# Start-up of the first layer norm: halved load of the first token tile, and the gain row broadcast through the tensor engine

A Trainium2 kernel in raw Bass, reviewed for correctness before it was run.

## The reference

~~~python
import jax, jax.numpy as jnp
from jax import lax
import numpy as np
D_MODEL = 1024
BATCH = 1
SEQ = 256
DEPTH = 2
N_DENSE = (DEPTH + 1) // 2
N_MOE = DEPTH // 2
MLA_HEADS = 8
MLA_NOPE = 64
MLA_ROPE = 32
MLA_QK = MLA_NOPE + MLA_ROPE
MLA_V = 64
MLA_Q_RANK = D_MODEL // 4
MLA_KV_RANK = D_MODEL // 4
ROPE_BASE = 10000.0
Q_BLOCK = 128
GLA_HEADS = 4
GLA_DK = 64
GLA_DV = 128
GLA_GATE_RANK = 16
GLA_TAU = 16.0
GLA_CHUNK = 16
POOL_WINDOWS = (2, 4, 8, 16)
POOL_GROUP = 128
POOL_WIDTH = 4 * POOL_GROUP
N_BRANCH = 3
BRANCH_WIDTH = 512
D_FF = 2816
N_EXPERTS = 8
TOP_K = 2
D_EXPERT = 1408
EPS = 1e-6
IN_SPLITS = (MLA_Q_RANK, MLA_KV_RANK, MLA_ROPE,
             GLA_HEADS * GLA_DK, GLA_HEADS * GLA_DK, GLA_HEADS * GLA_DV, GLA_GATE_RANK, GLA_HEADS * GLA_DV,
             POOL_WIDTH, N_BRANCH * D_MODEL)
D_IN = sum(IN_SPLITS)
kernel_name = 'hybrid_mla_gla_pool_gated_moe'
def rms_norm(x, g):
    xf = x.astype(jnp.float32)
    y = xf * lax.rsqrt(jnp.mean(xf * xf, axis=-1, keepdims=True) + EPS)
    return (y * g.astype(jnp.float32)).astype(x.dtype)
def rope(x, positions):
    half = x.shape[-1] // 2
    inv_freq = ROPE_BASE ** (-jnp.arange(half, dtype=jnp.float32) / half)
    ang = positions.astype(jnp.float32)[..., None] * inv_freq
    cos = jnp.cos(ang)[:, :, None, :]
    sin = jnp.sin(ang)[:, :, None, :]
    xf = x.astype(jnp.float32)
    x1, x2 = xf[..., :half], xf[..., half:]
    return jnp.concatenate([x1 * cos - x2 * sin, x2 * cos + x1 * sin], axis=-1).astype(x.dtype)
def causal_block_attention(q, k, v):
    B, S, H, Dq = q.shape
    nb = S // Q_BLOCK
    scale = Dq ** -0.5
    key_pos = jnp.arange(S)
    q_blocks = q.reshape(B, nb, Q_BLOCK, H, Dq).transpose(1, 0, 2, 3, 4)
    def one_block(args):
        i, qb = args
        s = jnp.einsum('bqhd,bkhd->bhqk', qb, k, preferred_element_type=jnp.float32) * scale
        q_pos = i * Q_BLOCK + jnp.arange(Q_BLOCK)
        s = jnp.where(key_pos[None, :] <= q_pos[:, None], s, -jnp.inf)
        p = jax.nn.softmax(s, axis=-1).astype(v.dtype)
        return jnp.einsum('bhqk,bkhv->bqhv', p, v)
    o = lax.map(one_block, (jnp.arange(nb), q_blocks))
    return o.transpose(1, 0, 2, 3, 4).reshape(B, S, H, v.shape[-1])
def mla_branch(c_q, c_kv, k_rope, positions, g_cq, w_uq, g_ckv, w_ukv, g_qk_q, g_qk_k):
    B, S, _ = c_q.shape
    q = (rms_norm(c_q, g_cq) @ w_uq).reshape(B, S, MLA_HEADS, MLA_QK)
    kv = (rms_norm(c_kv, g_ckv) @ w_ukv).reshape(B, S, MLA_HEADS, MLA_NOPE + MLA_V)
    k_nope, v = kv[..., :MLA_NOPE], kv[..., MLA_NOPE:]
    k_r = jnp.broadcast_to(k_rope[:, :, None, :], (B, S, MLA_HEADS, MLA_ROPE))
    k = jnp.concatenate([k_nope, k_r], axis=-1)
    q = rms_norm(q, g_qk_q)
    k = rms_norm(k, g_qk_k)
    q = jnp.concatenate([q[..., :MLA_NOPE], rope(q[..., MLA_NOPE:], positions)], axis=-1)
    k = jnp.concatenate([k[..., :MLA_NOPE], rope(k[..., MLA_NOPE:], positions)], axis=-1)
    o = causal_block_attention(q, k, v)
    return o.reshape(B, S, MLA_HEADS * MLA_V)
def gla_branch(q, k, v, gate_lr, out_gate, w_gate_up, b_gate, g_out):
    B, S, _ = q.shape
    N, C, H = S // GLA_CHUNK, GLA_CHUNK, GLA_HEADS
    f32 = jnp.float32
    log_a = jax.nn.log_sigmoid((gate_lr @ w_gate_up + b_gate).astype(f32)) / GLA_TAU
    qc = q.astype(f32).reshape(B, N, C, H, GLA_DK) * (GLA_DK ** -0.5)
    kc = k.astype(f32).reshape(B, N, C, H, GLA_DK)
    vc = v.astype(f32).reshape(B, N, C, H, GLA_DV)
    bc = jnp.cumsum(log_a.reshape(B, N, C, H, GLA_DK), axis=2)
    causal = jnp.tril(jnp.ones((C, C), dtype=bool))[None, None, :, :, None, None]
    diff = bc[:, :, :, None] - bc[:, :, None, :]
    decay = jnp.exp(jnp.where(causal, diff, -jnp.inf))
    attn = jnp.einsum('bnijhd,bnjhd->bnhij', qc[:, :, :, None] * decay, kc)
    o_intra = jnp.einsum('bnhij,bnjhv->bnihv', attn, vc)
    b_last = bc[:, :, -1]
    q_dec = qc * jnp.exp(bc)
    k_dec = kc * jnp.exp(b_last[:, :, None] - bc)
    a_last = jnp.exp(b_last)
    def step(state, xs):
        qd, kd, vv, al = xs
        o = jnp.einsum('bihd,bhdv->bihv', qd, state)
        state = al[..., None] * state + jnp.einsum('bjhd,bjhv->bhdv', kd, vv)
        return state, o
    xs = (jnp.moveaxis(q_dec, 1, 0), jnp.moveaxis(k_dec, 1, 0), jnp.moveaxis(vc, 1, 0), jnp.moveaxis(a_last, 1, 0))
    state0 = jnp.zeros((B, H, GLA_DK, GLA_DV), f32)
    _, o_inter = lax.scan(step, state0, xs)
    o = o_intra + jnp.moveaxis(o_inter, 0, 1)
    o = rms_norm(o.reshape(B, S, H, GLA_DV), g_out).astype(q.dtype)
    o = o * jax.nn.silu(out_gate.reshape(B, S, H, GLA_DV))
    return o.reshape(B, S, H * GLA_DV)
def pool_branch(u, w_pool, pool_scale):
    B, S, _ = u.shape
    uf = u.astype(jnp.float32).reshape(B, S, len(POOL_WINDOWS), POOL_GROUP)
    cs = jnp.cumsum(uf, axis=1)
    t1 = jnp.arange(1, S + 1, dtype=jnp.float32)
    outs = []
    for gi, w in enumerate(POOL_WINDOWS):
        c = cs[:, :, gi]
        c_shift = jnp.pad(c, ((0, 0), (w, 0), (0, 0)))[:, :S]
        mean = (c - c_shift) / jnp.minimum(t1, w)[None, :, None]
        outs.append(mean - uf[:, :, gi])
    pooled = jnp.stack(outs, axis=2).astype(u.dtype)
    y = jnp.einsum('bsgc,gcd->bsgd', pooled, w_pool).reshape(B, S, POOL_WIDTH)
    return y * pool_scale
def swiglu(h, w_gate, w_up, w_down):
    return (jax.nn.silu(h @ w_gate) * (h @ w_up)) @ w_down
def moe_ffn(h, w_router, w_e_gate, w_e_up, w_e_down):
    logits = jnp.einsum('bsd,de->bse', h, w_router, preferred_element_type=jnp.float32)
    top_vals, top_idx = lax.top_k(logits, TOP_K)
    top_w = jax.nn.softmax(top_vals, axis=-1)
    combine = jnp.sum(jax.nn.one_hot(top_idx, N_EXPERTS, dtype=jnp.float32) * top_w[..., None], axis=-2)
    combine = combine.astype(h.dtype)
    y = jnp.zeros_like(h)
    for e in range(N_EXPERTS):
        y = y + combine[..., e:e + 1] * swiglu(h, w_e_gate[e], w_e_up[e], w_e_down[e])
    return y
def setup_inputs(seed: int = 0) -> dict:
    key = jax.random.key(seed)
    ks = jax.random.split(key, 32)
    f32 = jnp.float32
    def w(k, shape, fan_in):
        return jax.random.normal(k, shape, f32) * fan_in ** -0.5
    def gain(k, shape):
        return 1.0 + 0.05 * jax.random.normal(k, shape, f32)
    x = jax.random.normal(ks[0], (BATCH, SEQ, D_MODEL), f32)
    offset = jax.random.randint(ks[1], (BATCH, 1), 0, 1024, dtype=jnp.int32)
    positions = jnp.arange(SEQ, dtype=jnp.int32)[None, :] + offset
    return {
        'x': x,
        'positions': positions,
        'g_mix': gain(ks[2], (DEPTH, D_MODEL)),
        'w_in': w(ks[3], (DEPTH, D_MODEL, D_IN), D_MODEL),
        'g_cq': gain(ks[4], (DEPTH, MLA_Q_RANK)),
        'w_uq': w(ks[5], (DEPTH, MLA_Q_RANK, MLA_HEADS * MLA_QK), MLA_Q_RANK),
        'g_ckv': gain(ks[6], (DEPTH, MLA_KV_RANK)),
        'w_ukv': w(ks[7], (DEPTH, MLA_KV_RANK, MLA_HEADS * (MLA_NOPE + MLA_V)), MLA_KV_RANK),
        'g_qk_q': gain(ks[8], (DEPTH, MLA_QK)),
        'g_qk_k': gain(ks[9], (DEPTH, MLA_QK)),
        'w_gla_gate_up': w(ks[10], (DEPTH, GLA_GATE_RANK, GLA_HEADS * GLA_DK), GLA_GATE_RANK),
        'b_gla_gate': 0.1 * jax.random.normal(ks[11], (DEPTH, GLA_HEADS * GLA_DK), f32),
        'g_gla_out': gain(ks[12], (DEPTH, GLA_DV)),
        'w_pool': w(ks[13], (DEPTH, len(POOL_WINDOWS), POOL_GROUP, POOL_GROUP), POOL_GROUP),
        'pool_scale': gain(ks[14], (DEPTH, POOL_WIDTH)),
        'w_branch': w(ks[15], (DEPTH, N_BRANCH, BRANCH_WIDTH, D_MODEL), BRANCH_WIDTH),
        'w_out': w(ks[16], (DEPTH, D_MODEL, D_MODEL), D_MODEL),
        'g_ffn': gain(ks[17], (DEPTH, D_MODEL)),
        'w_ffn_gate': w(ks[18], (N_DENSE, D_MODEL, D_FF), D_MODEL),
        'w_ffn_up': w(ks[19], (N_DENSE, D_MODEL, D_FF), D_MODEL),
        'w_ffn_down': w(ks[20], (N_DENSE, D_FF, D_MODEL), D_FF),
        'w_router': w(ks[21], (N_MOE, D_MODEL, N_EXPERTS), D_MODEL),
        'w_exp_gate': w(ks[22], (N_MOE, N_EXPERTS, D_MODEL, D_EXPERT), D_MODEL),
        'w_exp_up': w(ks[23], (N_MOE, N_EXPERTS, D_MODEL, D_EXPERT), D_MODEL),
        'w_exp_down': w(ks[24], (N_MOE, N_EXPERTS, D_EXPERT, D_MODEL), D_EXPERT),
    }
def reference(x, positions, g_mix, w_in, g_cq, w_uq, g_ckv, w_ukv, g_qk_q, g_qk_k, w_gla_gate_up, b_gla_gate,
              g_gla_out, w_pool, pool_scale, w_branch, w_out, g_ffn, w_ffn_gate, w_ffn_up, w_ffn_down,
              w_router, w_exp_gate, w_exp_up, w_exp_down):
    B, S, _ = x.shape
    split_points = np.cumsum(IN_SPLITS)[:-1].tolist()
    for layer in range(DEPTH):
        h = rms_norm(x, g_mix[layer])
        proj = h @ w_in[layer]
        (c_q, c_kv, k_rope, gla_q, gla_k, gla_v, gla_lr, gla_og, u_pool, gate_logits) = jnp.split(proj, split_points, axis=-1)
        y_a = mla_branch(c_q, c_kv, k_rope, positions, g_cq[layer], w_uq[layer], g_ckv[layer], w_ukv[layer],
                         g_qk_q[layer], g_qk_k[layer])
        y_b = gla_branch(gla_q, gla_k, gla_v, gla_lr, gla_og, w_gla_gate_up[layer], b_gla_gate[layer], g_gla_out[layer])
        y_c = pool_branch(u_pool, w_pool[layer], pool_scale[layer])
        ys = jnp.stack([y_a, y_b, y_c], axis=2)
        y_d = jnp.einsum('bsnc,ncd->bsnd', ys, w_branch[layer])
        gates = jax.nn.sigmoid(gate_logits.astype(jnp.float32).reshape(B, S, N_BRANCH, D_MODEL)).astype(x.dtype)
        merged = jnp.sum(gates * y_d, axis=2)
        x = x + merged @ w_out[layer]
        h = rms_norm(x, g_ffn[layer])
        i = layer // 2
        if layer % 2 == 0:
            x = x + swiglu(h, w_ffn_gate[i], w_ffn_up[i], w_ffn_down[i])
        else:
            x = x + moe_ffn(h, w_router[i], w_exp_gate[i], w_exp_up[i], w_exp_down[i])
    return x
_drawn_inputs = setup_inputs
def setup_inputs(seed=0):
    import zlib
    import numpy as np
    out = dict(_drawn_inputs(seed))
    spreads = {}
    factors = {'g_cq': 3.548, 'g_ckv': 2.795, 'g_qk_q': 4.46, 'g_qk_k': 4.525}
    for name, (base, spread) in spreads.items():
        noise = np.random.default_rng([zlib.crc32(name.encode()), seed]).standard_normal(out[name].shape)
        drawn = base * np.exp(spread * noise) if base else spread * noise
        out[name] = __import__('jax').numpy.asarray(drawn.astype(out[name].dtype))
    for name, factor in factors.items():
        out[name] = (out[name] * factor).astype(out[name].dtype)
    return out
~~~

## The kernel before

This version passed the check below.

Parts that the change does not touch are left out, as marked.

~~~python
import concourse.bass as bass
from concourse import mybir
from contextlib import ExitStack
import numpy as np
D, T, DEPTH, P = 1024, 256, 2, 128
KD = D // P
TT = T // P
H, NOPE, ROPE, DV = 8, 64, 32, 64
QK = NOPE + ROPE
HALF = ROPE // 2
RANK = D // 4
KR = RANK // P
GH, GDK, GDV, GRANK, GC = 4, 64, 128, 16, 16
TAU = 16.0
LEVELS = 8
WINDOWS = (2, 4, 8, 16)
NG = len(WINDOWS)
NBR, BW = 3, 512
KB = BW // P
DFF, NE, DE = 2816, 8, 1408
EPS = 1e-6
ROPE_BASE = 10000.0
BIG = 1024.0
NEG = -1e30
C_Q, C_KV, C_KR = 0, RANK, 2 * RANK
C_GQ = C_KR + ROPE
C_GK = C_GQ + GH * GDK
C_GV = C_GK + GH * GDK
C_LR = C_GV + GH * GDV
C_OG = C_LR + GRANK
C_U = C_OG + GH * GDV
C_G = C_U + NG * P
UF = DE
FT = UF // P
GROUPS = [(0, 3), (3, 3), (6, 3), (9, 2)]
UNIT_LOADS = ["G0", "U0", "G1", "U1", "D0", "G2", "U2", "D1", "G3", "U3", "D2", "D3"]
NDENSE = DFF // UF
CAP = 96
PASSES = -(-T // CAP)
HALVES = 2 * len(UNIT_LOADS)
NSPLIT, ESPLIT = 3, 4
HALF_OF = {f"{c}{g}": 2 * UNIT_LOADS.index(f"{c}{g}") for c in "GUD" for g in range(len(GROUPS))}
DENSE_AFTER = {HALF_OF[f"U{g}"] + 1: [("gu", g)] for g in range(4)}
EXPERT_AFTER = {3: [("gu", 0), ("scatter", 0)], 4: [("scatter", 1)], 6: [("tr", 0)], 7: [("gu", 1)], 11: [("tr", 1)], 13: [("gu", 2)],
                17: [("tr", 2)], 19: [("gu", 3)], 20: [("tr", 3)]}
BATCHES = [(0, 2), (2, 3), (5, 3)]
BATCH_IN = {1: 1, 3: 2}
BATCH_AFTER = {j: k for k, j in enumerate((7, 8, 9, 10, 13, 14, 15, 16))}
TSLOTS = 5
LOGIT_BANKS = (6, 7)
EARLY, EARLY_PAIRS = 4, 3
LEAD_ZEROS = (3, 3, 2)
DB = 4
COLUMN_ORDER = (0, 2, 1, 3)
# ... lines 55 to 85 left out
AUX, AUX_USES = place_aux()
# ... lines 87 to 89 left out
SLOT, NSLOT = 3072, 4
GB = P * max(n for _, n in GROUPS)
MB = 256
PIECES = 4
PARAMS = [("g_mix", DEPTH * KD), ("g_ffn", DEPTH * KD), ("g_cq", DEPTH * KR), ("g_ckv", DEPTH * KR),
          ("b_gla_gate", DEPTH * 2), ("g_gla_out", DEPTH), ("pool_scale", DEPTH * NG),
          ("g_qk_q", DEPTH), ("g_qk_k", DEPTH)]
PCOL, NPAR = {}, 0
# ... lines 98 to 100 left out
LOADS = (["va", "vb", "cq", "ckv", "gq", "gk", "uq", "oga", "ukv", "ogb", "ua", "ub"]
         + [f"g{i}" for i in range(5)] + ["pool"] + [f"g{i}" for i in range(5, 12)]
         + ["br00", "br01", "br20", "br21", "br10", "br11"] + ["out0", "out2", "out1", "out3"])
NL = len(LOADS)
LAST_USE = {"uq": "q11", "ukv": "kv11", "pool": "pl1"}
W_IN = {"va": (C_GV, 256), "vb": (C_GV + 256, 272), "cq": (C_Q, 256), "ckv": (C_KV, 288), "gq": (C_GQ, 256), "gk": (C_GK, 256),
        "oga": (C_OG, 256), "ogb": (C_OG + 256, 256), "ua": (C_U, 256), "ub": (C_U + 256, 256)}
GATE_LOADS = [f"g{i}" for i in range(12)]
BRANCH_LOADS = [f"br{n}{hf}" for n in (0, 2, 1) for hf in range(2)]
OUT_LOADS = [f"out{m}" for m in (0, 2, 1, 3)]
SPLIT = list(W_IN) + GATE_LOADS + BRANCH_LOADS + OUT_LOADS
SPLIT_NO = {name: i for i, name in enumerate(SPLIT)}
READER = {**{x: x for x in W_IN}, "ckv": "ckv1", "vb": "lr", **{x: f"b{x[2]}{x[3]}1" for x in BRANCH_LOADS},
          "out2": "w01", "out3": "w11"}
PIECE_WORDS = {x: KD // PIECES * W_IN[x][1] if x in W_IN else 512 for x in SPLIT}
OPEN = [f"g{i}" for i in range(0, 12, 2)] + ["out0", "out1"]
USED = [PIECES if x in OPEN else PIECES - 1 for x in SPLIT]
FIRST_ZEROS, MORE_ZEROS = 13, 5
# ... lines 119 to 122 left out
NB = 6
QUADS = [f"{a}{hf}" for a in range(TT) for hf in range(2)]
MIX_USES = (["hm00", "hm01", "va", "hm10", "hm11", "vb", "lr", "cq", "ckv0", "ckv1", "gq", "lt0", "lt1", "gk"]
# ... lines 126 to 134 left out
USES = [(L, u) for L in range(DEPTH) for u in MIX_USES]
# ... lines 136 to 145 left out
USE, MIX_END = place_uses()
def hybrid_trunk(nc, A, out):
    F32, F32R, I32, U32, BF16 = (mybir.dt.float32, mybir.dt.float32r, mybir.dt.int32, mybir.dt.uint32,
                                 mybir.dt.bfloat16)
    ALU, ACT, AX = mybir.AluOpType, mybir.ActivationFunctionType, mybir.AxisListType
    ADD, SUB, MUL, MAX, MIN = ALU.add, ALU.subtract, ALU.mult, ALU.max, ALU.min
    ctx = ExitStack()
    with ctx:
        def sb(name, shape, dt=F32):
            return ctx.enter_context(nc.sbuf_tensor(name, shape, dt))
        def over(*wanted):
            with ExitStack() as tmp:
                return [tmp.enter_context(nc.sbuf_tensor(name, shape, dt)) for name, shape, dt in wanted]
        sems = {}
        def sem(name):
            if name not in sems:
                sems[name] = ctx.enter_context(nc.semaphore(name))
            return sems[name]
        ring = sb("ring", [P, NSLOT, SLOT])
        x_tok = sb("x_tok", [P, TT, D])
        hT, = over(("hT", [P, KD, T], F32))
        hTe, w_hi_last = over(("hTe", [P, TSLOTS, 2, KD, CAP], F32R), ("w_hi_last", [P, 1, SLOT // 2], F32R))
# ... lines 168 to 182 left out
        sqs = [big[:, 5120:5120 + H * QK], big[:, 0:H * QK]]
        xn = big[:, 0:TT * D].rearrange("p (a d) -> p a d", a=TT)
        gain = big[:, TT * D:TT * D + D]
        squares = big[:, TT * D + D:TT * D + 2 * D]
        w_hi, w_lo, w_lo_last = over(("w_hi", [P, NSPLIT, SLOT // 2], F32R), ("w_lo", [P, NSPLIT, SLOT // 2], F32R),
# ... lines 188 to 195 left out
        PT = sb("PT", [P, 2, 3 * P])
# ... lines 197 to 200 left out
        PADW = max(WINDOWS)
# ... lines 202 to 228 left out
        ident = sb("ident", [P, P])
        ones = sb("ones", [P, P])
        zb = sb("zb", [P, P], BF16)
        maskc = sb("maskc", [P, 3 * P])
# ... lines 233 to 256 left out
        def by_row(ap, n):
            return ap.unsqueeze(2).broadcast_to([P, TT, n])
        def every(ap, n):
            return ap.unsqueeze(1).broadcast_to([ap.shape[0], n, T])
        rdiag = u[:, 0, PADW:PADW + T]
        mx = small[:, 16:20].rearrange("p (a b) -> p a b", a=2)
# ... lines 263 to 284 left out
        PS = ctx.enter_context(nc.psum_tensor("PS", [P, 8, 512], F32))
# ... lines 286 to 348 left out
        PER = len(UNIT_LOADS) // NSLOT
# ... lines 350 to 353 left out
            if x < 0:
                return
            before, y = divmod(x, len(SPLIT))
            last = SPLIT[y]
            if p < PIECES - 1 or last in OPEN:
                eng.wait_ge(sem("piece_used"), sum(USED) * before + sum(USED[:y]) + p + 1)
            elif last in GATE_LOADS:
                eng.wait_ge(sem("gate_full1"), gate_no(before, int(last[1:])) + 1)
            else:
                _, full, _, n = use(before, READER[last])
                eng.wait_ge(full, n + 1)
        def piece_no(L, name, p):
            return PIECES * (len(SPLIT) * L + SPLIT_NO[name]) + p
        def piece_of(L, name, p):
            n = PIECE_WORDS[name]
            s, _ = slot_of(L, name)
            return ring[:, s, p * n:(p + 1) * n], m_hi[:, p, 0:n], m_lo[:, p, 0:n]
        block = ctx.enter_context(nc.Block())
        @block.sync
        def _(sp):
            x_rows = A["x"].rearrange("b (a p) d -> p (b a) d", p=P)
            sp.dma_start(x_tok[:, 0, :], x_rows[:, 0, :]).then_inc(sem("x_in0"), 16)
            w_in, w_uq, w_ukv = A["w_in"], A["w_uq"], A["w_ukv"]
            def kp(ap):
                return ap.rearrange("(k p) c -> p k c", p=P)
            def mixer_read(L, name):
                if name in SPLIT:
                    sp.wait_ge(sem("m_lo_ready"), piece_no(L, name, PIECES - 1) + 1)
                    return
                _, full, _, n = use(L, LAST_USE[name])
                sp.wait_ge(full, n + 1)
            def unit_read(u, i):
                wait_lo(sp, u, 2 * i + 1)
            def mixer_load(L, name):
                s, _ = slot_of(L, name)
                i = LOADS.index(name)
                if i == NSLOT - 1 and L == 0:
                    sp.wait_ge(use(-1, "par")[1], 1)
                if i >= NSLOT:
                    mixer_read(L, LOADS[i - NSLOT])
                elif L > 0:
                    unit_read(dense_unit(NDENSE - 1), len(UNIT_LOADS) - NSLOT + i)
                def put(src, cols, first=0):
                    kk = src.shape[0] // P
                    dst = ring[:, s, first:first + kk * cols].rearrange("p (k c) -> p k c", k=kk)
                    sp.dma_start(dst, kp(src)).then_inc(sem(f"slot_full{s}"), 16)
                if name == "va" and L == 0:
                    c0, cn = W_IN[name]
                    half = KD // 2 * cn
                    sp.dma_start(ring[:, s, 0:half].rearrange("p (k c) -> p k c", k=KD // 2), kp(w_in[L, 0:D // 2, c0:c0 + cn]))\
                      .then_inc(sem("va_first"), 16)
                    put(w_in[L, D // 2:D, c0:c0 + cn], cn, half)
# ... lines 406 to 412 left out
                elif name == "pool":
                    dst = ring[:, s, 0:NG * P].rearrange("p (g c) -> p g c", g=NG)
                    sp.dma_start(dst, A["w_pool"][L].rearrange("g p c -> p g c")).then_inc(sem(f"slot_full{s}"), 16)
                elif name[:2] == "br":
                    n, hf = int(name[2]), int(name[3])
# ... lines 418 to 424 left out
            def unit_loads(kind, wg, wu, wd, x, uo):
                wg, wu, wd = wg[x], wu[x], wd[x]
                for i, name in enumerate(UNIT_LOADS):
# ... lines 428 to 438 left out
                    else:
                        w = wg if name[0] == "G" else wu
                        src = w[:, g0 * P:(g0 + gn) * P].rearrange("(k p) c -> p k c", p=P)
                        dst = ring[:, s, 0:KD * gn * P].rearrange("p (k c) -> p k c", k=KD)
                    sp.dma_start(dst, src).then_inc(sem(f"slot_full{s}"), 16)
            for i, name in enumerate(LOADS):
                mixer_load(0, name)
                if i == 0:
                    sp.dma_start(x_tok[:, 1, :], x_rows[:, 1, :]).then_inc(sem("x_in1"), 16)
                if i == 2:
                    for a in range(TT):
                        sp.dma_start(posi[:, a:a + 1], A["positions"][:, a * P:(a + 1) * P].rearrange("b p -> p b"))\
                          .then_inc(sem("pos_in"), 16)
                    for x, g in enumerate(("g_qk_q", "g_qk_k")):
                        for L in range(DEPTH):
                            sp.dma_start(grope[:, x, L, :], A[g][L:L + 1, NOPE:QK].broadcast_to([P, ROPE]))\
                              .then_inc(sem("grope_in"), 16)
            fg = A["w_ffn_gate"][0].rearrange("k (u c) -> u k c", c=UF)
            fu = A["w_ffn_up"][0].rearrange("k (u c) -> u k c", c=UF)
            fd = A["w_ffn_down"][0].rearrange("(u k) c -> u k c", k=UF)
            unit_loads(0, fg, fu, fd, 0, 0)
            with sp.Fori(1, NDENSE) as i:
                unit_loads(0, fg, fu, fd, i, i)
            for name in LOADS:
                mixer_load(1, name)
            eg, eu, ed = A["w_exp_gate"][0], A["w_exp_up"][0], A["w_exp_down"][0]
            unit_loads(1, eg, eu, ed, 0, 0)
            with sp.Fori(1, NE) as e:
                unit_loads(1, eg, eu, ed, e, e)
            y = out.rearrange("b (a p) d -> p (b a) d", p=P)
            def store(passes):
                for i, c in enumerate(COLUMN_ORDER):
                    a, d = divmod(c, 2)
                    sp.wait_ge(sem("sum_done"), i + 1 if isinstance(passes, int) else 4 * passes)
                    sp.dma_start(y[:, a, d * 512:(d + 1) * 512], x_tok[:, a, d * 512:(d + 1) * 512]).then_inc(sem("stored"), 16)
            sp.wait_ge(sem("passes_known"), 1)
            npass = sp.value_load(npi[0:1, 0:1], min_val=1, max_val=PASSES)
            store(1)
            with sp.If(npass > 1):
                with sp.Fori(1, npass) as r:
                    with sp.Fori(0, NE) as e:
                        unit_loads(1, eg, eu, ed, e, r * NE + e)
                store(npass)
                sp.wait_ge(sem("stored"), 128)
            sp.wait_ge(sem("stored"), 64)
        @block.tensor
        def _(pe):
# ... lines 486 to 499 left out
            def turn_h(L, which, a, c):
                w = 2 * L + (which == "hf")
                bank, full = begin(L, f"{which}{a}{c}")
                if w == 2 * DEPTH - 1:
                    evacuated(L, f"w{c}{a}")
                    rows = x_tok
                else:
                    pe.wait_ge(sem("xn_ready"), norm_block(w, a, c) + 1)
                    rows = xn
                for i in range(4):
                    mm = pe.transpose(bank[:, i * P:(i + 1) * P], rows[:, a, (4 * c + i) * P:(4 * c + i + 1) * P], ident[:, :])
                mm.then_inc(full, 1)
            def spread(w):
                if w == 1:
                    pe.wait_ge(sem("gate_free0"), gate_no(1, 0))
                pe.wait_ge(sem("diag_ready"), w + 1)
                pe.matmul(PS[:, 6, 0:T], ones[:, :], rdiag, start=True, stop=True).then_inc(sem("rnb_full"), 1)
            def used_piece(mm, L, name, p, full=None):
                if p < PIECES - 1 or name in OPEN:
# ... lines 519 to 563 left out
                                mm = pe.matmul(dsts[a], xx[:, kt, t], ww[:, k, :],
                                               start=(kt == 0 and y == 0 and (a == 0 or fulls[0] is not None)),
                                               stop=(kt == total - 1 and y == 2), skip_group_check=True)
                        if a == TT - 1:
                            used_piece(mm, L, name, p, fulls[a])
                    if a == 0 and fulls[0] is not None:
                        mm.then_inc(fulls[0], 1)
            def pair(L, name):
                bank, full = begin(L, name)
                by_pieces(L, name, [(full, [(bank[:, j * T:(j + 1) * T], j * P, P, None) for j in range(2)])])
            def by_tokens(L, name):
                bank, full = begin(L, name)
                return (full, [(bank[:, a * 256:(a + 1) * 256], 0, 256, a) for a in range(TT)])
            def zeros(n, b):
                for _ in range(n):
                    pe.matmul(PS[:, b, :], zb[:, :], zb[:, :].unsqueeze(1).broadcast_to([P, 4, P]), start=True, stop=True,
                              skip_group_check=True)
            IDLE_BANK = USE[(-1, "par")][0]
            pe.wait_ge(sem("zeros_ready"), 1)
            zeros(FIRST_ZEROS, IDLE_BANK)
            pe.wait_ge(sem("ident_ready"), 1)
            def parameters():
                pe.wait_ge(sem("params_in"), 16 * len(PARAMS))
                bank, full = begin(-1, "par")
                pe.transpose(bank[:, 0:NPAR], ring[0:NPAR, NSLOT - 1, 0:P], ident[0:NPAR, 0:NPAR]).then_inc(full, 1)
            def mixer(L):
                if L == 0:
                    turn_h(L, "hm", 0, 0), turn_h(L, "hm", 0, 1)
                    zeros(MORE_ZEROS, IDLE_BANK)
                bank, full = begin(L, "va")
                token_after_token(L, "va", [bank[:, a * 256:(a + 1) * 256] for a in range(TT)], [None, full],
                                  between={(0, 2 if L else 3): [lambda: turn_h(L, "hm", 1, 0)], (1, 0): [lambda: turn_h(L, "hm", 1, 1)]}, source="hm")
                if L == 0:
                    parameters()
                vb = by_tokens(L, "vb")
                bank, full = begin(L, "lr")
                by_pieces(L, "vb", [vb, (full, [(bank[0:GRANK, 0:T], 256, GRANK, None)])])
                spread(2 * L)
                by_pieces(L, "cq", [by_tokens(L, "cq")])
                groups = []
                for a in range(TT):
                    bank, full = begin(L, f"ckv{a}")
                    groups.append((full, [(bank[:, 0:RANK + ROPE], 0, RANK + ROPE, a)]))
# ... lines 607 to 823 left out
            def dense(u, first=False):
# ... lines 825 to 837 left out
                for j in range(HALVES):
# ... lines 839 to 845 left out
                    if name[0] == "D":
                        if first and name == "D0" and j % 2 == 0:
# ... lines 848 to 852 left out
                            for b in range(4, 8):
                                pe.matmul(PS[:, b, :], zb[:, :], zb[:, :].unsqueeze(1).broadcast_to([P, 4, P]), start=True,
                                          stop=True, skip_group_check=True)
                        if j % 2 == 0:
# ... lines 857 to 909 left out
            LAST_BANK = LOGIT_BANKS[1]
            pe.wait_ge(sem("tri_ready"), 1)
            pe.wait_ge(sem("msel_ready"), 1)
            pe.matmul(rank_of[1], ones[:, :], msel[:, 0, :], start=True, stop=False, skip_group_check=True)
            pe.matmul(rank_of[0], tri, msel[:, 0, :], start=False, stop=True, skip_group_check=True).then_inc(sem("rank_full"), 1)
            zeros(LEAD_ZEROS[0], idle_bank)
# ... lines 916 to 970 left out
            def row_scales(r):
# ... lines 972 to 978 left out
                if isinstance(r, int):
                    for a in range(TT):
                        mm = pe.matmul(totals, ones[:, :], msel[:, a, :], start=(a == 0), stop=(a == TT - 1))
                    mm.then_inc(sem("totals_full"), 1)
            def last_scatter(r, n, i):
# ... lines 984 to 1093 left out
        def _(pool):
            step = Chain(pool, sem("pool_step"))
            pool.memset(zb[:], 0.0).then_inc(sem("zeros_ready"), 1)
            pool.memset(ring[:, NSLOT - 1, 0:P], 0.0).then_inc(sem("rows_clear"), 1)
            for t, v in ((ident, 0.0), (ones, 1.0), (eps, EPS)):
                pool.memset(t[:], v).then_inc(sem("pool_step"), 1)
                step.n += 1
# ... lines 1101 to 1116 left out
            for v in range(1, LEVELS - 1):
# ... lines 1118 to 1122 left out
                step(pool.tensor_copy(lower[:, v - 1, :].rearrange("p (n m) -> p n m", m=64),
                                      x.unsqueeze(1).broadcast_to([P, 4, 64])))
            pool.iota(cnt[:, :], pattern=[[1, PADW]], base=1, channel_multiplier=0).then_inc(sem("iotas"), 1)
            pool.iota(sloti[:, :], pattern=[[1, CAP]], base=0, channel_multiplier=0).then_inc(sem("iotas"), 1)
            for L in range(DEPTH):
# ... lines 1128 to 1147 left out
                W = PADW + T
                step(pool.tensor_tensor(pwa[:, :, 1:W], u[:, :, 1:W], u[:, :, 0:W - 1], ADD))
                step(pool.tensor_tensor(pwb[:, 1:, 3:W], pwa[:, 1:, 3:W], pwa[:, 1:, 1:W - 2], ADD))
                step(pool.tensor_tensor(pwa[:, 2:, 7:W], pwb[:, 2:, 7:W], pwb[:, 2:, 3:W - 4], ADD))
                step(pool.tensor_tensor(pwb[:, 3, 15:W], pwa[:, 3, 15:W], pwa[:, 3, 7:W - 8], ADD))
                for g, w in enumerate(WINDOWS):
                    win = (pwa if g % 2 == 0 else pwb)[:, g, :]
                    step(pool.tensor_tensor(win[:, PADW:2 * PADW], win[:, PADW:2 * PADW], winf[:, g, :], MUL))
                    step(pool.tensor_scalar(win[:, PADW:W], win[:, PADW:W], 1.0 / w, None, MUL))
                    pool.tensor_tensor(u[:, g, PADW:W], win[:, PADW:W], u[:, g, PADW:W], SUB).then_inc(sem("pooled"), 1)
                _, f, _, n = use(L, "pt7")
                pool.wait_ge(f, n + 1)
                pool.memset(attn[:, :, :], 0.0).then_inc(sem("attn_clear"), 1)
                for v in range(3, LEVELS + 1):
                    decayed(v)
            _, f, _, n = use(DEPTH - 1, "pl1")
            pool.wait_ge(f, n + 1)
            step(pool.memset(tri, 1.0))
            pool.affine_select(out=tri, in_=tri, compare_op=ALU.is_ge, fill=0.0, base=-1, pattern=[[1, P]],
                               channel_multiplier=-1).then_inc(sem("tri_ready"), 1)
        @block.scalar
        def _(act):
            rows = ring[:, NSLOT - 1, 0:P]
            act.dma_start(gain, A["g_mix"][0:1, :].broadcast_to([P, D])).then_inc(sem("gain_in"), 16)
            act.wait_ge(sem("rows_clear"), 1)
            for name, n in PARAMS:
                r0 = PCOL[name]
                wide = QK if name in ("g_qk_q", "g_qk_k") else P
                src = A[name] if wide == QK else A[name].rearrange("l (k p) -> (l k) p", p=P)
                act.dma_start(rows[r0:r0 + n, 0:wide], src).then_inc(sem("params_in"), 16)
            act.dma_start(wgu[:, :, :], A["w_gla_gate_up"].rearrange("l r c -> r l c")).then_inc(sem("gu_in"), 16)
            act.dma_start(wr[:, :, :], A["w_router"][0].rearrange("(k p) e -> p k e", p=P)).then_inc(sem("router_in"), 16)
            def full(L, name):
                bank, f, free, n = use(L, name)
                act.wait_ge(f, n + 1)
                return bank, free
            def freed(L, name):
                _, _, free, n = use(L, name)
                act.wait_ge(free, n + 1)
            def pcol(name, i=0, rows=P):
                return par[0:rows, PCOL[name] + i:PCOL[name] + i + 1]
            def two(ap):
                return ap.rearrange("p (a t) -> p a t", a=2)
            def split(L, name, pieces=range(PIECES)):
                s, r = slot_of(L, name)
                if (L, name) == (0, "va") and max(pieces) < PIECES // 2:
                    act.wait_ge(sem("va_first"), 16)
                else:
                    act.wait_ge(sem(f"slot_full{s}"), 16 * r)
                for p in pieces:
                    piece_done(act, L, name, p)
                    raw, hi, _ = piece_of(L, name, p)
                    act.activation(hi, raw, ACT.Copy).then_inc(sem("m_hi_ready"), 1)
            FIRST, LAST = range(PIECES - 1), [PIECES - 1]
            def load_gain(w):
                act.dma_start(gain, A[("g_mix", "g_ffn")[w % 2]][w // 2:w // 2 + 1, :].broadcast_to([P, D])).then_inc(sem("gain_in"), 16)
            def squared(w, a):
                if w == 0:
                    act.wait_ge(sem(f"x_in{a}"), 16)
                if a:
                    act.wait_ge(sem("squared"), 2 * w + 1)
                act.activation(squares, x_tok[:, a, :], ACT.Square, accum_out=ssn[:, a:a + 1]).then_inc(sem("squared"), 1)
            def roots(w):
                act.wait_ge(sem("squared"), 2 * w + 2)
                act.activation(inv_rms(w), ssn[:, :], ACT.Sqrt, bias=eps[:, 0:1], scale=1.0 / D).then_inc(sem("rn_ready"), 1)
            def high(w, a, c):
                bank, free = full(w // 2, f"{('hm', 'hf')[w % 2]}{a}{c}")
                x = bank.rearrange("p (k t) -> p k t", t=P)
                k = slice(4 * c, 4 * c + 4)
                if w == 2 * DEPTH - 1:
                    act.activation(hT[:, k, a * P:(a + 1) * P], x, ACT.Copy).then_inc(free, 1)
                else:
                    act.activation(h_hi[:, k, a * P:(a + 1) * P], x, ACT.Copy).then_inc(sem("h_hi_ready"), 1)
            def token_high(a, c):
                d = slice(c * 512, (c + 1) * 512)
                act.wait_ge(sem("xn_ready"), norm_block(2 * DEPTH - 1, a, c) + 1)
                act.activation(htok_hi[:, a, d], xn[:, a, d], ACT.Copy).then_inc(sem("htok_hi_ready"), 1)
            def spread(w):
                act.wait_ge(sem("rnb_full"), w + 1)
                act.activation(rnb[:, :], PS[:, 6, 0:T], ACT.Copy).then_inc(sem("rnb_set"), 1)
            def mixer(L):
# ... lines 1229 to 1236 left out
                if L == 0:
# ... lines 1238 to 1240 left out
                    c = PCOL["g_qk_q"]
                    act.activation(par[NOPE:QK, c:c + 2 * DEPTH], ones[NOPE:QK, 0:2 * DEPTH], ACT.Copy).then_inc(sem("gains_ready"), 1)
                squared(w, 0), squared(w, 1), roots(w)
                split(L, "cq", FIRST)
# ... lines 1245 to 1541 left out
        def _(dve):
# ... lines 1543 to 1554 left out
            def tables():
                TWO_PI = 2 * np.pi
# ... lines 1557 to 1563 left out
                step(dve.tensor_copy(posf, posi))
                step(dve.tensor_tensor(ang[:, 0, :].rearrange("p (a j) -> p a j", a=TT), posf.unsqueeze(2).broadcast_to([P, TT, HALF]),
                                       invf[:, :].unsqueeze(1).broadcast_to([P, TT, HALF]), MUL))
                for j, shift in ((1, 0.25), (2, 0.0)):
                    step(dve.tensor_scalar(angk, ang[:, 0, :], 1 / TWO_PI, shift, MUL, ADD))
# ... lines 1569 to 1585 left out
            def rope_factors():
# ... lines 1587 to 1589 left out
                for L in range(DEPTH):
                    for x in range(2):
                        g = grope[:, x, L, :].rearrange("p (s j) -> p s j", s=2)
                        by_cos, by_sin = (ropes[:, L, x, i, :, :].rearrange("p a (s j) -> p a s j", s=2) for i in range(2))
                        for s in range(2):
                            gs, other = (g[:, i, :].unsqueeze(1).broadcast_to([P, TT, HALF]) for i in (s, 1 - s))
                            dve.tensor_tensor(by_cos[:, :, s, :], cos, gs, MUL)
                            ins = dve.scalar_tensor_tensor(by_sin[:, :, s, :], sin, 1.0 if s else -1.0, other, MUL, MUL)
                step(ins)
            def latent_inverse(L):
                dve.wait_ge(sem("latent_roots"), L + 1)
                step(dve.reciprocal(rl[:, :], rl[:, :]))
                two_rl = rl.rearrange("p (g a) -> p g a", g=2)
                dve.tensor_tensor(two_rl, two_rl, inv_rms(2 * L).unsqueeze(1).broadcast_to([P, 2, TT]), MUL)\
                   .then_inc(sem("latent_inverse"), 1)
                dve.wait_ge(sem("latent_inverse"), L + 1)
                bank, free = full(L, "cq")
                for a in range(TT):
                    ins = dve.tensor_scalar(latn[:, a, 0:RANK], bank[:, a * RANK:(a + 1) * RANK], rl[:, a:a + 1], None, MUL)
                ins.then_inc(free, 1)
            def turn_rope(x, tmp, by_cos, by_sin, last):
                for s in range(2):
                    ins = dve.tensor_tensor(tmp[..., s * HALF:(s + 1) * HALF], x[..., (1 - s) * HALF:(2 - s) * HALF],
                                            by_sin[..., s * HALF:(s + 1) * HALF], MUL)
                step(ins)
                step(dve.tensor_tensor(x, x, by_cos, MUL))
                last(dve.tensor_tensor(x, x, tmp, ADD))
            def gained(w, a, c):
                d = slice(c * 512, (c + 1) * 512)
                dve.wait_ge(sem("gain_in"), 16 * (w + 1))
                if w == 0:
                    dve.wait_ge(sem(f"x_in{a}"), 16)
                dve.tensor_tensor(xn[:, a, d], x_tok[:, a, d], gain[:, d], MUL).then_inc(sem("xn_ready"), 1)
            def low(w, a, c):
                bank, free = full(w // 2, f"{('hm', 'hf')[w % 2]}{a}{c}")
                y = (slice(None), slice(4 * c, 4 * c + 4), slice(a * P, (a + 1) * P))
                dve.wait_ge(sem("h_hi_ready"), norm_block(w, a, c) + 1)
                dve.tensor_tensor(h_lo[y], bank.rearrange("p (k t) -> p k t", t=P), h_hi[y].bitcast(F32), SUB).then_inc(free, 1)
            def token_low(a, c):
                d = slice(c * 512, (c + 1) * 512)
                dve.wait_ge(sem("htok_hi_ready"), norm_block(0, 0, 0) + a + 2 * c + 1)
                dve.tensor_tensor(htok_lo[:, a, d], xn[:, a, d], htok_hi[:, a, d].bitcast(F32), SUB).then_inc(sem("htok_lo_ready"), 1)
            def inverse(w):
                dve.wait_ge(sem("rn_ready"), w + 1)
                ins = dve.reciprocal(inv_rms(w), inv_rms(w))
                if w % 2 == 0:
                    step(ins)
                    x = 4 * DEPTH + w
                    ins = dve.tensor_scalar(rns[:, x:x + 2], inv_rms(w), 0.5, None, MUL)
                ins.then_inc(sem("rn_set"), 1)
                dve.wait_ge(sem("rn_set"), w + 1)
            def diagonal(w):
                if w == 0:
                    dve.wait_ge(sem("inv_freq"), HALF)
# ... lines 1644 to 1651 left out
            FIRST, LAST = range(PIECES - 1), [PIECES - 1]
            def mixer(L):
# ... lines 1654 to 1659 left out
                def x_dense(a, c):
                    x = x_tok[:, a, c * 512:(c + 1) * 512]
                    dve.scalar_tensor_tensor(x, PS[:, 4 + 2 * a + c, :], inv_rms(w - 1, a), x, MUL, ADD).then_inc(sem("x_dense"), 1)
                    dve.wait_ge(sem("x_dense"), 2 * a + c + 1)
# ... lines 1664 to 1719 left out
                turn_rope(krt[:, 0, :, :], krt[:, 1, :, :], by_cos, by_sin, step)
                by_cos, by_sin = (ropes[:, L, 0, i, :, :].unsqueeze(2).broadcast_to([P, TT, H, ROPE]) for i in range(2))
                turn_rope(qt[:, :, :, NOPE:QK], qtmp, by_cos, by_sin, lambda ins: ins.then_inc(sem("q_turned"), 1))
                for a in range(TT):
# ... lines 1724 to 1726 left out
                dve.tensor_tensor(rk16.rearrange("p (a h) -> p a h", a=TT), rk16.rearrange("p (a h) -> p a h", a=TT),
                                  sskr.unsqueeze(2).broadcast_to([P, TT, H]), ADD).then_inc(sem("k_sums"), 1)
                split(L, "ua", FIRST)
                dve.wait_ge(sem("qk_roots"), L + 1)
# ... lines 1731 to 1733 left out
                for x in QUADS:
                    a, hf = int(x[0]), int(x[1])
                    bank, free = full(L, f"kv{x}")
                    rk = rk16[:, a * H + 4 * hf:a * H + 4 * hf + 4].unsqueeze(2).broadcast_to([P, 4, NOPE])
                    dve.tensor_tensor(kt_[:, a, 4 * hf:4 * hf + 4, 0:NOPE],
                                      bank.rearrange("p (h c) -> p h c", h=4)[:, :, 0:NOPE], rk, MUL).then_inc(free, 1)
                for a in range(TT):
                    rk = rk16[:, a * H:(a + 1) * H].unsqueeze(2).broadcast_to([P, H, ROPE])
                    ins = dve.tensor_tensor(kt_[:, a, :, NOPE:QK], krt[:, 0, a, :].unsqueeze(1).broadcast_to([P, H, ROPE]), rk, MUL)
                ins.then_inc(sem("k_scaled"), 1)
                out_gate(1)
# ... lines 1745 to 1755 left out
                def longer(v):
                    dve.wait_ge(sem("upper_exp"), level(L, v))
                    x = halves(cum[:, :, :].rearrange("p d t -> p (d t)"), v)
                    ends = x[:, :, 0, -1:].broadcast_to([P, T >> (v - 1), 1 << (v - 1)])
                    dve.tensor_tensor(x[:, :, 1, :], x[:, :, 1, :], ends, ADD).then_inc(sem("cum_ready"), 1)
                    dve.wait_ge(sem("cum_ready"), level(L, v + 1))
                def to_end(v):
                    if v > 2:
                        dve.wait_ge(sem("qkd_ready"), level(L, v - 2))
                    x = halves(cum[:, :, :].rearrange("p d t -> p (d t)"), v)
                    ends = x[:, :, 0, -1:].broadcast_to([P, T >> (v - 1), 1 << (v - 1)])
                    dve.tensor_tensor(halves(wexp[:, v % 2, :], v)[:, :, 0, :], ends, x[:, :, 0, :], SUB)\
                       .then_inc(sem("to_end"), 1)
# ... lines 1769 to 1773 left out
                if L == 0:
                    dve.wait_ge(sem("gains_ready"), 1)
                    dve.wait_ge(sem("router_in"), 16)
                    c = PCOL["g_ffn"] + (DEPTH - 1) * KD
                    dve.tensor_tensor(wr[:, :, :], wr[:, :, :], par[:, c:c + KD].unsqueeze(2).broadcast_to([P, KD, NE]), MUL)\
                       .then_inc(sem("router_ready"), 1)
                for x in QUADS:
# ... lines 1781 to 1811 left out
                def near(v):
                    if v == 0:
                        dve.wait_ge(sem("attn_clear"), L + 1)
                    for c in range(2):
# ... lines 1816 to 1818 left out
                        if v == 0:
                            ins = dve.copy_predicated(attn[:, c, :].rearrange("p (n t) -> p n t", t=P),
                                                      ident[:, :].bitcast(I32).unsqueeze(1).broadcast_to([P, 4, P]),
                                                      bank.rearrange("p (n t) -> p n t", t=P))
                        elif v < LEVELS - 1:
# ... lines 1824 to 1925 left out
                def x_plus(c, a):
                    bank, free = full(L, f"w{c}{a}")
                    x = x_tok[:, a, c * 512:(c + 1) * 512]
                    dve.scalar_tensor_tensor(x, bank, 0.5, x, MUL, ADD).then_inc(free, 1)
                    freed(L, f"w{c}{a}")
# ... lines 1931 to 2000 left out
            def chosen(a):
# ... lines 2002 to 2005 left out
                step(dve.tensor_copy(rf8[:, a, 0:2], ri8[:, a, 0:2]))
                step(dve.tensor_tensor(m12[:, a, :, :], iot8[:, :].unsqueeze(1).broadcast_to([P, 2, NE]),
                                       rf8[:, a, 0:2].unsqueeze(2).broadcast_to([P, 2, NE]), ALU.is_equal))
                dve.tensor_tensor(msel[:, a, :], m12[:, a, 0, :], m12[:, a, 1, :], ADD).then_inc(sem("msel_ready"), 1)
                dve.wait_ge(sem("msel_ready"), a + 1)
# ... lines 2011 to 2014 left out
            def selected(a, e0, ne):
                dve.tensor_tensor(psel[:, a, e0:e0 + ne], slots[:, :].unsqueeze(1).broadcast_to([P, ne, CAP]),
                                  pos[:, a, e0:e0 + ne].unsqueeze(2).broadcast_to([P, ne, CAP]), ALU.is_equal)\
                   .then_inc(sem("psel_ready"), 1)
            mixer(0)
# ... lines 2020 to 2043 left out
            def added(r, e, part):
                for c in (2 * part, 2 * part + 1):
                    b, uses = aux_use(r, "scatter", e, c)
                    wait_aux_full(dve, b, uses)
                    a, d = divmod(c, 2)
                    x = x_tok[:, a, d * 512:(d + 1) * 512]
                    dve.scalar_tensor_tensor(x, PS[:, 4 + b, :], wt[:, a, e - 1:e], x, MUL, ADD).then_inc(sem(f"aux_free{b}"), 1)
            def expert(r, e, n):
# ... lines 2052 to 2091 left out
            def weigh():
# ... lines 2093 to 2096 left out
                pairs = rsm[:, 4:8].rearrange("p (j a) -> p j a", j=2)
                step(dve.tensor_tensor(pairs, pairs, inv_rms(2 * DEPTH - 1).unsqueeze(1).broadcast_to([P, 2, TT]), MUL))
                for a in range(TT):
                    step(dve.tensor_scalar(wt[:, a, :], m12[:, a, 1, :], rsm[:, 6 + a:7 + a], None, MUL))
# ... lines 2101 to 2156 left out
_INS = ["x", "positions", "g_mix", "w_in", "g_cq", "w_uq", "g_ckv", "w_ukv", "g_qk_q", "g_qk_k", "w_gla_gate_up",
        "b_gla_gate", "g_gla_out", "w_pool", "pool_scale", "w_branch", "w_out", "g_ffn", "w_ffn_gate", "w_ffn_up",
        "w_ffn_down", "w_router", "w_exp_gate", "w_exp_up", "w_exp_down"]
def kernel(**inputs):
# ... lines 2161 to 2166 left out
    for name in _INS:
        a = _np.ascontiguousarray(inputs[name])
        arrays[f"in_{name}_dram"] = a
        aps[name] = nc.dram_tensor(f"in_{name}_dram", a.shape, _mybir.dt.from_np(a.dtype), kind="ExternalInput").ap()
    out = nc.dram_tensor("out_dram", (1, T, D), _mybir.dt.float32, kind="ExternalOutput").ap()
# ... lines 2172 to 2175 left out
~~~

## The change

The change shortens the path to the first normalised block. The first token tile arrives as two column halves, so the first gain product can start once its half is in SBUF. The gain is fetched as a single row instead of 128 broadcast rows. A ones-column matmul spreads that row over all partitions into two PSUM banks, which the vector engine reads in place of the SBUF gain for the first norm.

~~~diff
--- before.py
+++ after.py
@@ -371,9 +371,10 @@
         block = ctx.enter_context(nc.Block())
         @block.sync
         def _(sp):
             x_rows = A["x"].rearrange("b (a p) d -> p (b a) d", p=P)
-            sp.dma_start(x_tok[:, 0, :], x_rows[:, 0, :]).then_inc(sem("x_in0"), 16)
+            for c in range(2):
+                sp.dma_start(x_tok[:, 0, c * 512:(c + 1) * 512], x_rows[:, 0, c * 512:(c + 1) * 512]).then_inc(sem("x_in0"), 16)
             w_in, w_uq, w_ukv = A["w_in"], A["w_uq"], A["w_ukv"]
             def kp(ap):
                 return ap.rearrange("(k p) c -> p k c", p=P)
             def mixer_read(L, name):
@@ -581,8 +582,12 @@
             IDLE_BANK = USE[(-1, "par")][0]
             pe.wait_ge(sem("zeros_ready"), 1)
             zeros(FIRST_ZEROS, IDLE_BANK)
             pe.wait_ge(sem("ident_ready"), 1)
+            pe.wait_ge(sem("gain_in"), 16)
+            for c in range(2):
+                mm = pe.matmul(PS[:, 6 + c, :], ones[0:1, :], gain[0:1, c * 512:(c + 1) * 512], start=True, stop=True)
+            mm.then_inc(sem("first_gain"), 1)
             def parameters():
                 pe.wait_ge(sem("params_in"), 16 * len(PARAMS))
                 bank, full = begin(-1, "par")
                 pe.transpose(bank[:, 0:NPAR], ring[0:NPAR, NSLOT - 1, 0:P], ident[0:NPAR, 0:NPAR]).then_inc(full, 1)
@@ -1167,9 +1172,9 @@
                                channel_multiplier=-1).then_inc(sem("tri_ready"), 1)
         @block.scalar
         def _(act):
             rows = ring[:, NSLOT - 1, 0:P]
-            act.dma_start(gain, A["g_mix"][0:1, :].broadcast_to([P, D])).then_inc(sem("gain_in"), 16)
+            act.dma_start(gain[0:1, :], A["g_mix"][0:1, :]).then_inc(sem("gain_in"), 16)
             act.wait_ge(sem("rows_clear"), 1)
             for name, n in PARAMS:
                 r0 = PCOL[name]
                 wide = QK if name in ("g_qk_q", "g_qk_k") else P
@@ -1202,9 +1207,9 @@
             def load_gain(w):
                 act.dma_start(gain, A[("g_mix", "g_ffn")[w % 2]][w // 2:w // 2 + 1, :].broadcast_to([P, D])).then_inc(sem("gain_in"), 16)
             def squared(w, a):
                 if w == 0:
-                    act.wait_ge(sem(f"x_in{a}"), 16)
+                    act.wait_ge(sem(f"x_in{a}"), 16 if a else 32)
                 if a:
                     act.wait_ge(sem("squared"), 2 * w + 1)
                 act.activation(squares, x_tok[:, a, :], ACT.Square, accum_out=ssn[:, a:a + 1]).then_inc(sem("squared"), 1)
             def roots(w):
@@ -1617,10 +1622,11 @@
             def gained(w, a, c):
                 d = slice(c * 512, (c + 1) * 512)
                 dve.wait_ge(sem("gain_in"), 16 * (w + 1))
                 if w == 0:
-                    dve.wait_ge(sem(f"x_in{a}"), 16)
-                dve.tensor_tensor(xn[:, a, d], x_tok[:, a, d], gain[:, d], MUL).then_inc(sem("xn_ready"), 1)
+                    dve.wait_ge(sem("first_gain"), 1)
+                    dve.wait_ge(sem(f"x_in{a}"), 16 if a else 16 * (c + 1))
+                dve.tensor_tensor(xn[:, a, d], x_tok[:, a, d], gain[:, d] if w else PS[:, 6 + c, :], MUL).then_inc(sem("xn_ready"), 1)
             def low(w, a, c):
                 bank, free = full(w // 2, f"{('hm', 'hf')[w % 2]}{a}{c}")
                 y = (slice(None), slice(4 * c, 4 * c + 4), slice(a * P, (a + 1) * P))
                 dve.wait_ge(sem("h_hi_ready"), norm_block(w, a, c) + 1)
~~~

## The check

The check is the build for the chip, then a run in the instruction-level simulator with its race detector on. The run must end, and the outputs must be finite and agree with the reference within bounds. The ways it can end:

A. it passes
B. a data race: two accesses to the same memory (SBUF, PSUM or DRAM) that nothing orders, a PSUM bank conflict among them
C. a semaphore race: a wait that different increments can meet, or an increment or clear that is not ordered with a wait and can change what the wait sees
D. deadlock or hang: instructions wait on each other for ever, whether the build finds the cycle, the simulator stops, or the run times out
E. NaN or inf turns up in an output or on the way
F. wrong values: finite, but they differ from the reference by more than the check allows
G. a read of memory that was never written or still holds another tile's data, or an access out of bounds
H. the build refuses the kernel: no space, an operand or instruction that the hardware rules do not allow, or a check of the builder such as low-precision accumulation
I. the chip stops the program with an error

## The review, before the run

**Gain row.** `act.dma_start(gain[0:1, :], ...)` adds 16 to `gain_in`, and PE waits `gain_in >= 16` before reading `gain[0:1, ...]`. For `w == 0` DVE now reads `PS[:, 6 + c, :]`, so the 127 unloaded rows are never touched there. The later `load_gain(1)` overwrites the row. Its guard is hidden, but it already had to follow the first four gain products. Those wait `first_gain`, which follows the PE read.

**`ones` readiness.** PE now uses `ones` right after `ident_ready`. Pool memsets `ident`, `ones` and `eps` with three `pool_step` increments before finishing `ident`. The next chained step should wait for all three, although that line is hidden. Probably safe.

**Banks 6 and 7.**
- The mixer rotation has `NB = 6`, so `IDLE_BANK` and the `turn_h` outputs stay below bank 6.
- Both matmuls are [1,128] by [1,512] in fp32, one full bank each, with start and stop set.
- `first_gain` rides on the second matmul. PE completes matmuls in order, so both banks are ready at 1.
- The next visible writer of bank 6 is `spread(0)`. PE has by then run all four `turn_h(0, "hm", ...)`, each behind `xn_ready`, so DVE's reads are over. Gate matmuls come later still.

**Operands.** `tensor_tensor` takes one SBUF and one PSUM input, which is allowed. Multiplying by 1.0 with K=1 adds no meaningful error.

**Deadlock.** PE needs the ACT DMA and Pool's `ident_ready`. DVE needs PE's `first_gain`. None of these needs DVE first, so there is no cycle. One more semaphore is used, and the limit is unlikely to be reached.

**`x_in0`, the place that deserves the least trust.** Sync issues two DMAs back to back:

`for c in range(2): sp.dma_start(x_tok[:, 0, c * 512:(c + 1) * 512], ...).then_inc(sem("x_in0"), 16)`

Nothing waits between them, so both are in flight on one semaphore.
- ACT's `squared(0, 0)` waits 32, the full total, and is sound.
- DVE's `gained(0, 0, 1)` also waits 32 and is sound.
- DVE's `gained(0, 0, 0)` waits `16 * (c + 1)` = 16, a partial total that either transfer can contribute to.

The Trainium skill, "DMA: Bandwidth & Descriptors", says a DMA's 16 is a count of up to 16 engines that finish independently. It adds that one issuing queue does not complete in order, and asks for one semaphore per in-flight slot. A [128, 512] half uses 16 engines. If the first half has 12 engines landed and the second has 4, the semaphore reads 16. DVE then multiplies columns 0 to 511 while some partitions of that half are still missing.

Program order on Sync orders only the issue. No other wait on DVE covers the first half: `gain_in` and `first_gain` concern the gain alone.

The rest of the visible code avoids this pattern. `x_in0` and `x_in1` are separate, and the split `va` load gives its first half its own `va_first`. `params_in` is waited at its full total of `16 * len(PARAMS)`. `slot_full{s}` is reused for a slot only after the previous load has been read. So the version that passed is no evidence that the detector accepts a partial count over two concurrent DMAs.

The simulator may land the halves in order with correct numbers, but a race detector should object to a wait that either increment can meet. The main route to a pass is a detector that treats DMAs of one queue as completing in order. Reporting the same hole as a data race on `x_tok` is the next possibility.

A 0.23, B 0.09, C 0.58, D 0.02, E 0.01, F 0.02, G 0.02, H 0.02, I 0.01

Forecast: C

## The result

The version failed with a semaphore race.

~~~text
SemaphoreRace: DVE (I-15563) waits for semaphore $100 x_in0 >= 16, which can be met by SP (I-52) (incremented it to 16) and also by SP (I-53) (incremented it to 32): on hardware the wait may pass after either.
~~~

## The repair

A later version passed the same check. Against the failing version:

~~~diff
--- before.py
+++ after.py
@@ -367,19 +367,20 @@
         def piece_of(L, name, p):
             n = PIECE_WORDS[name]
             s, _ = slot_of(L, name)
             return ring[:, s, p * n:(p + 1) * n], m_hi[:, p, 0:n], m_lo[:, p, 0:n]
         block = ctx.enter_context(nc.Block())
         @block.sync
         def _(sp):
             x_rows = A["x"].rearrange("b (a p) d -> p (b a) d", p=P)
             for c in range(2):
-                sp.dma_start(x_tok[:, 0, c * 512:(c + 1) * 512], x_rows[:, 0, c * 512:(c + 1) * 512]).then_inc(sem("x_in0"), 16)
+                sp.dma_start(x_tok[:, 0, c * 512:(c + 1) * 512], x_rows[:, 0, c * 512:(c + 1) * 512])\
+                  .then_inc(sem(("x_in0", "x_in0b")[c]), 16)
             w_in, w_uq, w_ukv = A["w_in"], A["w_uq"], A["w_ukv"]
             def kp(ap):
                 return ap.rearrange("(k p) c -> p k c", p=P)
             def mixer_read(L, name):
                 if name in SPLIT:
                     sp.wait_ge(sem("m_lo_ready"), piece_no(L, name, PIECES - 1) + 1)
                     return
                 _, full, _, n = use(L, LAST_USE[name])
                 sp.wait_ge(full, n + 1)
@@ -1202,19 +1203,21 @@
                 for p in pieces:
                     piece_done(act, L, name, p)
                     raw, hi, _ = piece_of(L, name, p)
                     act.activation(hi, raw, ACT.Copy).then_inc(sem("m_hi_ready"), 1)
             FIRST, LAST = range(PIECES - 1), [PIECES - 1]
             def load_gain(w):
                 act.dma_start(gain, A[("g_mix", "g_ffn")[w % 2]][w // 2:w // 2 + 1, :].broadcast_to([P, D])).then_inc(sem("gain_in"), 16)
             def squared(w, a):
                 if w == 0:
-                    act.wait_ge(sem(f"x_in{a}"), 16 if a else 32)
+                    act.wait_ge(sem(f"x_in{a}"), 16)
+                    if a == 0:
+                        act.wait_ge(sem("x_in0b"), 16)
                 if a:
                     act.wait_ge(sem("squared"), 2 * w + 1)
                 act.activation(squares, x_tok[:, a, :], ACT.Square, accum_out=ssn[:, a:a + 1]).then_inc(sem("squared"), 1)
             def roots(w):
                 act.wait_ge(sem("squared"), 2 * w + 2)
                 act.activation(inv_rms(w), ssn[:, :], ACT.Sqrt, bias=eps[:, 0:1], scale=1.0 / D).then_inc(sem("rn_ready"), 1)
             def high(w, a, c):
                 bank, free = full(w // 2, f"{('hm', 'hf')[w % 2]}{a}{c}")
                 x = bank.rearrange("p (k t) -> p k t", t=P)
@@ -1618,19 +1621,19 @@
                                             by_sin[..., s * HALF:(s + 1) * HALF], MUL)
                 step(ins)
                 step(dve.tensor_tensor(x, x, by_cos, MUL))
                 last(dve.tensor_tensor(x, x, tmp, ADD))
             def gained(w, a, c):
                 d = slice(c * 512, (c + 1) * 512)
                 dve.wait_ge(sem("gain_in"), 16 * (w + 1))
                 if w == 0:
                     dve.wait_ge(sem("first_gain"), 1)
-                    dve.wait_ge(sem(f"x_in{a}"), 16 if a else 16 * (c + 1))
+                    dve.wait_ge(sem("x_in0b" if (a, c) == (0, 1) else f"x_in{a}"), 16)
                 dve.tensor_tensor(xn[:, a, d], x_tok[:, a, d], gain[:, d] if w else PS[:, 6 + c, :], MUL).then_inc(sem("xn_ready"), 1)
             def low(w, a, c):
                 bank, free = full(w // 2, f"{('hm', 'hf')[w % 2]}{a}{c}")
                 y = (slice(None), slice(4 * c, 4 * c + 4), slice(a * P, (a + 1) * P))
                 dve.wait_ge(sem("h_hi_ready"), norm_block(w, a, c) + 1)
                 dve.tensor_tensor(h_lo[y], bank.rearrange("p (k t) -> p k t", t=P), h_hi[y].bitcast(F32), SUB).then_inc(free, 1)
             def token_low(a, c):
                 d = slice(c * 512, (c + 1) * 512)
                 dve.wait_ge(sem("htok_hi_ready"), norm_block(0, 0, 0) + a + 2 * c + 1)
~~~

## Which parts matter

Each of these was run through the same check:

- only the part of the repair at lines 376 to 376 (from `sp.dma_start(x_tok[:, 0, c * 512:(c + 1) * 512], x_rows[:, 0, c * 512:`) of the failing version: deadlocked ("DeadlockException: Deadlock detected! / simulate(): machine quiescent with 30 timeline(s) still parked — deadlock: /   core 0 I-11837: parked on SemWait { wait: SyncWait { sync_type: semaphore, id: 110, ant_name: Some("bank_free5"), wait_mode: sem_ge_imm, wait_value: Some(2), wait_reg: None }, receive_overhead_ns: 8 }")
- only the part of the repair at lines 1211 to 1211 (from `act.wait_ge(sem(f"x_in{a}"), 16 if a else 32)`) of the failing version: failed with a semaphore race, as before
- only the part of the repair at lines 1627 to 1627 (from `dve.wait_ge(sem(f"x_in{a}"), 16 if a else 16 * (c + 1))`) of the failing version: failed with a semaphore race, as before
- the repair without its part at lines 376 to 376 (from `sp.dma_start(x_tok[:, 0, c * 512:(c + 1) * 512], x_rows[:, 0, c * 512:`) of the failing version: failed with a semaphore race, as before
- the repair without its part at lines 1211 to 1211 (from `act.wait_ge(sem(f"x_in{a}"), 16 if a else 32)`) of the failing version: deadlocked ("DeadlockException: Deadlock detected! / simulate(): machine quiescent with 13 timeline(s) still parked — deadlock: /   core 0 I-11837: parked on SemWait { wait: SyncWait { sync_type: semaphore, id: 110, ant_name: Some("bank_free5"), wait_mode: sem_ge_imm, wait_value: Some(2), wait_reg: None }, receive_overhead_ns: 8 }")
- the repair without its part at lines 1627 to 1627 (from `dve.wait_ge(sem(f"x_in{a}"), 16 if a else 16 * (c + 1))`) of the failing version: deadlocked ("DeadlockException: Deadlock detected! / simulate(): machine quiescent with 30 timeline(s) still parked — deadlock: /   core 0 I-11837: parked on SemWait { wait: SyncWait { sync_type: semaphore, id: 110, ant_name: Some("bank_free5"), wait_mode: sem_ge_imm, wait_value: Some(2), wait_reg: None }, receive_overhead_ns: 8 }")

## Why

**The fault.** Sync now loads the first token tile with two transfers that count on one semaphore:

`for c in range(2):`
`sp.dma_start(x_tok[:, 0, c * 512:(c + 1) * 512], ...).then_inc(sem("x_in0"), 16)`

No wait stands between them, so both can be in flight together. The total is 32. On DVE, `gained` waits for `16 if a else 16 * (c + 1)`. For `w = 0`, `a = 0`, `c = 0` that is 16, half of the total.

The author-side arithmetic would be "16 means the first half is in". That holds only if the first transfer finishes before the second adds anything, and no line says so. Issue order on Sync is not completion order.

**The message.** It names a DVE wait `x_in0 >= 16` and two SP increments, to 16 and to 32. The printed code has two increments of `x_in0`, the trips `c = 0` and `c = 1`, which count to 16 and 32. The printed DVE wait of 16 on it is the one for `a = 0`, `c = 0`. Either transfer can meet that wait, and only the first carries columns 0 to 511.

The waits for 32, in `squared(0, 0)` and in `gained(0, 0, 1)`, take both increments. The printed message does not name them.

**The repair.** Sync gives each half its own semaphore, `sem(("x_in0", "x_in0b")[c])`. Now 16 on `x_in0` comes from the first half alone and is its full count. This removes the ambiguity itself and does not merely quiet the check.

The other two parts move the waits to the new counts. ACT waits 16 on both semaphores before it squares the whole row. DVE waits on `x_in0b` for `(a, c) == (0, 1)` and on `x_in{a}` otherwise.

**What the runs of parts decide.**
- Every run without the Sync part still fails with the semaphore race: the ACT part alone, the DVE part alone, and both together. Both transfers still feed `x_in0`, and a wait for 16 remains.
- The Sync part alone deadlocks. `x_in0` then ends at 16, while ACT's `squared(0, 0)` and DVE's `gained(0, 0, 1)` still wait for 32.
- The repair without the ACT part deadlocks. Only ACT's wait for 32 is left unreachable.
- The repair without the DVE part deadlocks. Only DVE's wait for 32 is left unreachable.

In code order, Sync's two increments come first, at the head of its stream. The waits for 32 come later, on ACT and DVE. The waiter is ACT or DVE; there is no holder that could still act, because no increment of `x_in0` remains.

So the Sync line removes the race, and the two wait lines keep the program able to finish. All three are needed.

**What has nothing to do with it.** The single-row gain load, the matmuls into `PS[:, 6 + c, :]`, `first_gain` and the PSUM operand in `gained` stay unchanged in the version that passed.

**Not settled.** The deadlock text names an instruction parked on `bank_free5 >= 2`, not the wait on `x_in0`. Its engine and the chain between the two are not shown. The text "as before" does not say which wait was named in the partial runs that raced. Whether the failing version would have given wrong numbers is not shown either.

## On a chip

The fault could do harm on a chip: DVE could multiply columns 0 to 511 while some partitions of that half had not landed, and no printed line would catch the wrong `xn`. This rests on the Trainium skill, "DMA: Bandwidth & Descriptors", which says that two DMAs in flight on one semaphore can fill each other's count and reports stale partitions from this on trn2. This kernel on a chip is not run.

## The review in hindsight

The review named the fault and the letter. The deciding step was to evaluate the expression `16 * (c + 1)` for `c = 0` and set the result, 16, against the total of 32 from two transfers with no wait between them. It called 16 "a partial total that either transfer can contribute to", which is what the tool reported.

It also separated the sound waits from the unsound one: both waits for 32 need the full total. The comparison with `va_first`, `x_in1` and `params_in` was useful. It showed that each of these either has its own semaphore or is waited for at the sum, so in the printed code the earlier pass was no evidence about partial counts over concurrent transfers.

Its main route to a pass was a detector that takes DMAs of one queue as completing in order. The message closes that route. The places it called safe, banks 6 and 7, the `ones` row and `first_gain`, stand unchanged in the version that passed. No real flaw is visible.

## What to carry to other kernels

When one DMA is split into pieces so that a reader can start early, list every wait on its semaphore and compare each threshold with the total of all increments that may be in flight. A wait for the full total is not met until all of those increments have arrived; a wait for part of it can be met by a mix of them, so check that each piece has a separate semaphore or that a wait orders the transfers, because the order of issue on a queue is not the order of completion. When a semaphore is split, change every wait on the old total in the same edit: the runs above in which the semaphore was split deadlocked whenever a wait for 32 was left behind.
